# A change to a kernel

A Trainium2 kernel in Tile. Each change is traced through the code before it is run; then its result is given, and at the end why.

## The inputs

From the reference program:

~~~python
D_MODEL = 1024
BATCH = 1
SEQ = 1024
DEPTH = 1
HEAD_DIM = 64
NA_HEADS = 8
NA_WIDTH = NA_HEADS * HEAD_DIM
NA_KH = 8
NA_KW = 16
GRID_W = 64
SWA_Q_HEADS = 8
SWA_KV_HEADS = 2
SWA_WIDTH = SWA_Q_HEADS * HEAD_DIM
SWA_KV_WIDTH = SWA_KV_HEADS * HEAD_DIM
SWA_WINDOW = 128
SWA_BLOCK = 128
ROPE_THETA = 10000.0
MIX_WIDTH = NA_WIDTH + SWA_WIDTH
LN_EPS = 1e-5
MASK_VALUE = -1e30
SECTION_WIDTHS = (NA_WIDTH, NA_WIDTH, NA_WIDTH, NA_WIDTH, SWA_WIDTH, SWA_KV_WIDTH, SWA_KV_WIDTH, SWA_WIDTH)
IN_WIDTH = sum(SECTION_WIDTHS)
SPLIT_POINTS = tuple(sum(SECTION_WIDTHS[:i + 1]) for i in range(len(SECTION_WIDTHS) - 1))
DEEPNORM_ALPHA = (2.0 * DEPTH) ** 0.25
DEEPNORM_BETA = (8.0 * DEPTH) ** -0.25
kernel_name = "hymba_natten_swa_deepnorm_encoder"
_drawn_inputs = setup_inputs
def setup_inputs(seed: int = 0) -> dict:
    key = jax.random.key(seed)
    k_x, k_in, k_rpb, k_sink, k_out, k_g, k_b = jax.random.split(key, 7)
    x = jax.random.normal(k_x, (BATCH, SEQ, D_MODEL), jnp.float32)
    col_scale = jnp.concatenate([
        jnp.ones((2 * NA_WIDTH,), jnp.float32),
        jnp.full((NA_WIDTH,), DEEPNORM_BETA, jnp.float32),
        jnp.ones((NA_WIDTH + SWA_WIDTH + SWA_KV_WIDTH,), jnp.float32),
        jnp.full((SWA_KV_WIDTH,), DEEPNORM_BETA, jnp.float32),
        jnp.ones((SWA_WIDTH,), jnp.float32),
    ])
    w_in = jax.random.normal(k_in, (DEPTH, D_MODEL, IN_WIDTH), jnp.float32) * (D_MODEL ** -0.5) * col_scale
    rel_pos_bias = 0.02 * jax.random.normal(k_rpb, (DEPTH, NA_HEADS, 2 * NA_KH - 1, 2 * NA_KW - 1), jnp.float32)
    sink_logits = 0.5 * jax.random.normal(k_sink, (DEPTH, SWA_Q_HEADS), jnp.float32)
    w_out = jax.random.normal(k_out, (DEPTH, MIX_WIDTH, D_MODEL), jnp.float32) * (MIX_WIDTH ** -0.5) * DEEPNORM_BETA
    ln_gain = 1.0 + 0.02 * jax.random.normal(k_g, (DEPTH, D_MODEL), jnp.float32)
    ln_bias = 0.02 * jax.random.normal(k_b, (DEPTH, D_MODEL), jnp.float32)
    return {"x": x, "w_in": w_in, "rel_pos_bias": rel_pos_bias, "sink_logits": sink_logits,
            "w_out": w_out, "ln_gain": ln_gain, "ln_bias": ln_bias}
def setup_inputs(seed=0):
    import zlib
    import numpy as np
    out = dict(_drawn_inputs(seed))
    spreads = {}
    factors = {'rel_pos_bias': 64.0, 'sink_logits': 64.0, 'ln_gain': 7.316, 'ln_bias': 7.415}
    for name, (base, spread) in spreads.items():
        noise = np.random.default_rng([zlib.crc32(name.encode()), seed]).standard_normal(out[name].shape)
        drawn = base * np.exp(spread * noise) if base else spread * noise
        out[name] = __import__('jax').numpy.asarray(drawn.astype(out[name].dtype))
    for name, factor in factors.items():
        out[name] = (out[name] * factor).astype(out[name].dtype)
    return out
~~~

## The kernel

This version passes the check below. Parts that the changes do not touch are left out, as marked.

~~~python
from contextlib import ExitStack
import concourse.bass as bass
import concourse.tile as tile
from concourse import mybir
from concourse.masks import make_identity
F32 = mybir.dt.float32
F32R = mybir.dt.float32r
F16 = mybir.dt.float16
I32 = mybir.dt.int32
AF = mybir.ActivationFunctionType
ALU = mybir.AluOpType
S = 1024
D = 1024
HD = 64
GW = 64
ROWS = 16
KT = D // 128
ALPHA = 2.0 ** 0.25
# ... lines 19 to 39 stand in the diff
BOFF = (0, NKEY[0], NKEY[0], NKEY[0] + NKEY[1])
BTOT = 2 * (NKEY[0] + NKEY[1] + NKEY[3])
ROPE_PERM = list(range(0, 16)) + list(range(32, 48)) + list(range(16, 32)) + list(range(48, 64))
SWAP = list(range(16, 32)) + list(range(0, 16))
def hybrid_block(ctx, tc, xT, x, wt, wv, wo, bias, sink, gain, lbias, cos, sin, bmask, out):
# ... lines 45 to 51 stand in the diff
    ps2 = ctx.enter_context(tc.tile_pool(name="ps2", bufs=2, space=PS))
    ps1 = ctx.enter_context(tc.tile_pool(name="ps1", bufs=1, space=PS))
    def bank(tag):
        bufs = {"pj": 2, "s": 3, "t": 2, "ot": 1}[tag]
# ... lines 56 to 84 stand in the diff
    class Op:
        def __init__(self, eng, fn, deps, prio):
            self.eng, self.fn, self.deps, self.step = eng, fn, [d for d in deps if d is not None], None
            self.prio, self.born, self.lag = prio, clock["step"], 2 if eng == "sp" else 0
        def emit(self):
            self.fn()
            self.step = -1 if clock["step"] is None else clock["step"]
    def enq(eng, fn, *deps, prio=1):
        op = Op(eng, fn, deps, prio)
        if clock["step"] is None:
            op.emit()
        else:
            queues[eng].append(op)
        return op
    def pop(eng, n, top=1):
        q = queues[eng]
        ready = [op for op in q if op.prio <= top and all(d.step is not None and d.step + d.lag < clock["step"] for d in op.deps)]
        for op in sorted(ready, key=lambda op: op.prio)[:n]:
            q.remove(op)
            op.emit()
    def need(*ops):
        for op in ops:
            if op.step is None:
                need(*op.deps)
                queues[op.eng].remove(op)
                op.emit()
# ... lines 111 to 188 stand in the diff
        live = clock["step"] is not None
        sl = slice(512 * half, 512 * half + 512)
# ... lines 191 to 197 stand in the diff
        o5 = enq(eng, lambda: mul.tensor_add(raw, raw, sw), o3, o4)
        return raw, o1, o5
    def evac(name, half, ps):
        sl = slice(512 * half, 512 * half + 512)
        kind = name.rstrip("0123")
        p = int(name[-1]) if name[-1].isdigit() else 0
        if kind in ("kb", "qb"):
            raw, o1, o5 = rope(ps, half)
            if kind == "kb":
                split_k("b", half, raw, o5)
            else:
                split_q(f"b{p}", half, raw, o5)
            return [o1]
        if kind == "k":
            return split_k(p, half, ps)
        if kind == "q":
            return split_q(p, half, ps)
        e = 4 + p if kind == "zb" else p
# ... lines 216 to 231 stand in the diff
            need(*groups[-2])
        return bank("pj")
    def project(name):
        n = ORDER.index(name)
        w_split(2 * n + 2)
        for half in range(2):
            ps = new_group()
            for k in range(KT):
                if k % 4 == 0:
                    need(w_ops[2 * n + k // 4])
# ... lines 242 to 249 stand in the diff
            groups.append(evac(name, half, ps))
            yield
    fill = []
    def pump_all(names):
        fill.extend(project(n) for n in names)
        pump(10 ** 6)
    def pump(n):
        while n > 0 and fill:
# ... lines 258 to 260 left out
            except StopIteration:
                fill.pop(0)
    with ExitStack() as vctx:
        vp = vctx.enter_context(tc.tile_pool(name="vp", bufs=2))
        vw = vctx.enter_context(tc.tile_pool(name="vw", bufs=1))
        wvh, wvl = [], []
        warm = vp.tile([128, 512], F16, name="warm", bufs=1)
        nc.vector.memset(warm, 0.0)
        ps = bank("ot")
        for _ in range(6):
            nc.tensor.matmul(ps, warm[:, :128], warm, start=True, stop=True)
        def load_x(half, k, cuts=(0, 512)):
            raw = vp.tile([128, 512], F32, tag="xr", name="xraw", bufs=4)
            for a, b in zip(cuts, cuts[1:]):
                nc.sync.dma_start(raw[:, a:b], xT[half, k, :, a:b])
                yield
            for a, b in zip(cuts, cuts[1:]):
                (nc.scalar.copy if len(cuts) == 2 else nc.vector.tensor_copy)(xh[half, k][:, a:b], raw[:, a:b])
                yield
            for a, b in zip(cuts, cuts[1:]):
                nc.vector.tensor_sub(xl[half, k][:, a:b], raw[:, a:b], xh[half, k][:, a:b].bitcast(F32))
                yield
        def load_wv(k, cuts=(0, 640)):
            raw = vp.tile([128, 640], F32, tag="wvr", name="wvraw", bufs=3)
            for a, b in zip(cuts, cuts[1:]):
                nc.sync.dma_start(raw[:, a:b], wv[k, :, a:b])
# ... lines 287 to 289 left out
            wvh.append(h)
            wvl.append(l)
            for a, b in zip(cuts, cuts[1:]):
                nc.scalar.copy(h[:, a:b], raw[:, a:b])
                yield
            for a, b in zip(cuts, cuts[1:]):
                nc.vector.tensor_sub(l[:, a:b], raw[:, a:b], h[:, a:b].bitcast(F32))
                yield
        def interleave(*gens):
            gens = list(gens)
            while gens:
                gens = [g for g in gens if next(g, g) is not g]
        def v_mms(ps, t, a, k, passes=(0, 1, 2)):
            ts = slice(128 * (t % 4), 128 * (t % 4) + 128)
            cs = slice(320 * a, 320 * a + 320)
            for i in passes:
# ... lines 306 to 319 stand in the diff
            first = load_wv(0, (0, 320, 640)), load_x(0, 0, (0, 256, 512))
            for i in (0, 1, 1):
                next(first[i])
            interleave(*first)
            interleave(load_wv(1), load_x(0, 1))
            for k in range(KT):
                if k + 2 < KT:
                    interleave(load_wv(k + 2), load_x(0, k + 2))
# ... lines 328 to 355 stand in the diff
        for i0, i1 in ((0, 4), (4, 5)):
            ps = bank("s")
            for i in range(i0, i1):
                nc.tensor.transpose(ps[:, 128 * (i - i0):128 * (i - i0) + 128], vmax[:, 128 * i:128 * i + 128], identf)
            nc.vector.tensor_reduce(cm[:, i0:i1], ps[:, :128 * (i1 - i0)].rearrange("p (i c) -> p i c", c=128),
                                    axis=mybir.AxisListType.X, op=ALU.max)
        nc.vector.tensor_scalar_max(cm, cm, 2.0 ** -100)
        nc.vector.tensor_scalar(p2.bitcast(I32), cm.bitcast(I32), 0x7F800000, None, op0=ALU.bitwise_and)
        nc.vector.tensor_scalar_mul(ss[:, 1, :], p2, 2.0 ** -14)
        nc.vector.reciprocal(ss[:, 0, :], ss[:, 1, :])
        nc.vector.tensor_scalar_mul(ss[:, 1, :], ss[:, 1, :], 1.0 / PSCALE)
        scr = vw.tile([128, 640], F32, name="scr")
        for i0, i1 in ((0, 4), (4, 5)):
            ps = bank("s")
            for i in range(i0, i1):
                nc.tensor.transpose(ps[:, 128 * (i - i0):128 * (i - i0) + 128],
                                    ss[:, 0, i:i + 1].to_broadcast([128, 128]), identf)
            nc.vector.tensor_copy(scr[:, 128 * i0:128 * i1], ps[:, :128 * (i1 - i0)])
        nc.vector.tensor_copy(vsc[:, 0:4], ss[:, 1, 0:4])
# ... lines 375 to 381 stand in the diff
            nc.vector.tensor_mul(v32[t], v32[t], scr)
            nc.scalar.copy(vt[:, :, 0, :], v3)
            nc.vector.tensor_sub(vt[:, :, 1, :], v3, vt[:, :, 0, :])
            nc.gpsimd.tensor_scalar_mul(vb[:, t], vt[:, 8:10], 1.0)
            nc.sync.dma_start(
                vd[:, 128 * t:128 * t + 128, :].rearrange("q p e -> p q e"),
                vt[:, 0:8].rearrange("p (q h) i e -> p q (h i e)", h=2))
# ... lines 389 to 396 stand in the diff
    def gather_v(p, b):
        w = WINW[b]
        t = ap.tile([128, 4, 256], F16, tag="va", name=f"va{p}_{b}", bufs=5)
        bulk["last"] = bulk["step"]
        nc.sync.dma_start(t[:4 * w], vwin[b][p].rearrange("(g i) (c e) -> (i c) g e", g=4, e=256))
        va[p, b] = t
    def unit_list():
        us = []
        for p in range(4):
            for j in range(2):
                for i in range(8):
                    us.append(("b", p, j, i, i % 2 == 1))
        for p in range(4):
            for j in range(2):
                for b in range(4):
                    for half in range(2):
                        us.append(("a", p, j, (b, half), half == 1))
        return us
    units = unit_list()
    split = [ap.tile([128, 3, 2, 128], F16, name=f"split{i}", bufs=1) for i in range(NSPLIT)]
    sns = [ap.tile([128, 388], F32, name=f"sn{i}", bufs=1) for i in range(2)]
# ... lines 418 to 421 left out
    st = {}
    on = {}
    def geom(u):
        g, p, j, t, _ = u
        if g == "a":
            b, half = t
            w = WINW[b]
            return NKEY[b], [4 * w] * 3
        lo, hi = max(t - 1, 0), min(t + 2, 8)
        return 128 * (hi - lo), [128] * (hi - lo)
    def stage_load(u):
        g, p, j, t, _ = u
        n, _c = geom(u)
        if g == "a":
            b, half = t
            if half == 0 and b != 2:
                bulk["last"] = clock["step"] + 1
# ... lines 439 to 446 stand in the diff
        ps = bank("s")
        if g == "a":
            b, half = t
# ... lines 450 to 456 stand in the diff
            lo = max(t - 1, 0) * 128
            kv = p // 2
            sl = [stks[w, "b", kv][:, lo:lo + n] for w in ("kh", "kl")]
            bias_t = bm[:, 128 if t == 0 else 0:(128 if t == 0 else 0) + n]
            h = 2 * p + j
            init = nsk[:, h:h + 1]
        nc.tensor.matmul(ps[:, :n], q, sl[0], start=True, stop=False)
        nc.tensor.matmul(ps[:, :n], q, sl[1], start=False, stop=True)
        s0 = sns[units.index(u) % 2]
        sn = s0[:, 384 - n:]
# ... lines 467 to 473 stand in the diff
        st[u, "nm"] = nm
    def stage_exp(u):
        n, _c = geom(u)
        m = n + 1 if u[0] == "b" else n
        sn, nm = st.pop((u, "sn")), st.pop((u, "nm"))
        pt = st.pop((u, "ps"))
        k = units.index(u) % 4
        if k == 0:
            st["sm"] = ap.tile([128, 4], F32, tag="sm", name="sm", bufs=4)
        sm = st["sm"]
        st[units.index(u) // 4, "sm"] = sm
        nc.scalar.activation(pt[:, :m], sn[:, :m], AF.Exp, bias=nm, scale=-1.0, accum_out=sm[:, k:k + 1])
        st[u, "p"] = pt
    def stage_tr(u):
        g, p, j, t, _ = u
        n, ch = geom(u)
        pt = st.pop((u, "p"))
        c, m = ch[0], len(ch)
        hl = split[units.index(u) % NSPLIT]
        src = pt[:, :n].rearrange("p (k c) -> p k c", c=c)
        nc.scalar.activation(hl[:, :m, 0, :c], src, AF.Copy, scale=PSCALE)
        nc.vector.scalar_tensor_tensor(hl[:, :m, 1, :c], src, PSCALE, hl[:, :m, 0, :c],
                                       op0=ALU.mult, op1=ALU.subtract)
        tr = ap.tile([128, 6, 128], F16, tag="tr", name="tr", bufs=BH)
        nc.sync.dma_start(tr[:, :2 * m, :], hl[:, :m].rearrange("p k i c -> p (k i c)"), transpose=True)
        st[u, "tr"] = tr
    def quad(q):
        g, p, j, t, _ = units[4 * q]
        return g, p, j, t // 4 if g == "b" else t[0] // 2
    def stage_pv(q):
        ps = st[q, "o"] = bank("t")
        for m in range(4):
            u = units[4 * q + m]
            g, p, j, t, _ = u
            n, ch = geom(u)
            tr = st.pop((u, "tr"))
            c = ch[0]
            mms = []
            for i in range(len(ch)):
                if g == "a":
                    b, half = t
                    v = [va[p, b][:c, i + half, 128 * j + 64 * e:128 * j + 64 * e + 64] for e in range(2)]
# ... lines 516 to 519 left out
            for i, (a, b_) in enumerate(mms):
                nc.tensor.matmul(ps[:, HD * m:HD * m + HD], a, b_, start=(i == 0), stop=(i == len(mms) - 1))
    def stage_on(q):
        g, p, j, h = quad(q)
        ps = st.pop((q, "o"))
        ri = ap.tile([128, 4], F32, tag="ri", name="ri", bufs=4)
        nc.vector.reciprocal(ri, st.pop((q, "sm")))
        if j == 0:
            on[g, p, h] = ap.tile([128, 4, 2, HD], F32, tag="on", name="on", bufs=2)
        nc.vector.tensor_mul(on[g, p, h][:, :, j, :], ps[:, :4 * HD].rearrange("p (m e) -> p m e", e=HD),
                             ri.unsqueeze(2).to_broadcast([128, 4, HD]))
    def stage_ot(q):
# ... lines 532 to 534 left out
        need(*stk_ops.get(f"zb{p}" if g == "b" else f"z{p}", ()))
        ps = bank("ot")
        o = on.pop((g, p, h))
        for i in range(4):
            nc.tensor.transpose(ps[:, 128 * i:128 * i + 128], o[:, i].rearrange("p h e -> p (h e)"), identf)
        if g == "b":
            z = zt[4 + p][:, 512 * h:512 * h + 512]
            nc.vector.scalar_tensor_tensor(z, ps, z_col(4 + p), z, op0=ALU.mult, op1=ALU.mult)
        else:
            for i in range(2):
                b = 2 * h + i
# ... lines 546 to 552 stand in the diff
    def pump_to(u):
        n = 0
        for k, c in enumerate(FILL_N):
            u0, u1 = FILL_AT[k], FILL_AT[k + 1]
            n += int(c * min(max((u - u0) / (u1 - u0), 0), 1))
        pump(n - pumped[0])
# ... lines 559 to 566 stand in the diff
    WO_SEQ = [(e, a) for a in range(2) for e in EO[:4]] + [(e, a) for e in EO[4:] for a in range(2)]
    wo_parts = {}
# ... lines 569 to 582 stand in the diff
            h, l = wo_parts[n]
            eng.tensor_sub(l, wo_raw.pop(n), h.bitcast(F32))
        eng, q = (nc.vector, "dve") if n % 3 == 2 else (nc.gpsimd, "pool")
        hi_eng = "act" if clock["step"] is not None or WO_SEQ[n][1] == 1 else "dve"
        o = enq(hi_eng, hi, load_ops.get(("wo", n)))
        o = enq(q, lo, o)
        wo_ops[n] = o
        if 4 <= n < 7:
# ... lines 591 to 597 stand in the diff
            m_ops[e].append(enq("pool", lambda h=h: nc.gpsimd.tensor_sub(
                ml[e][:, h], zt[e][:, h], mh[e][:, h].bitcast(F32)), o))
    LT, LP = LTT, LPP
    LO = LP + 4
    NU = len(units)
    def out_mms(t, a, ps, es, c=None):
        w = 512 if c is None else 256
        o = 0 if c is None else 256 * c
        ts, cs = slice(128 * t, 128 * t + 128), slice(o, o + w)
        ps = ps[:, o:o + w]
        for e in es:
            n = WO_SEQ.index((e, a))
            if n in wo_ops:
                need(wo_ops[n], *m_ops.get(e, ()))
            woh, wol = wo_parts[n]
            for i, (lh, rh) in enumerate(((mh[e], woh), (mh[e], wol), (ml[e], woh))):
                nc.tensor.matmul(ps, lh[:, ts], rh[:, cs],
                                 start=(e == EO[0] and i == 0), stop=(e == EO[-1] and i == 2))
                yield
    obank = {}
    def out_head(ts, es, tag):
        for t in ts:
            if tag == "pj":
                obank[t, 0] = new_group()
                groups.append([])
            elif tag is not None:
                obank[t, 0] = bank(tag)
        for e in es:
            for t in ts:
                yield from out_mms(t, 0, obank[t, 0], [e])
    def final():
        actx.close()
# ... lines 630 to 640 stand in the diff
                wo_split(n)
        for e in EO[4:]:
            m_split(e, slice(512, S), nc.scalar.copy, nc.vector.tensor_sub)
        gb, bb = zslot("gb"), zslot("bb")
# ... lines 645 to 647 left out
        def x_load(t):
            if t < 8:
                xrs[t] = fp.tile([128, D], F32, tag="xr", name="xr", bufs=NX)
                nc.sync.dma_start(xrs[t], x[t])
        def residual(t, a, ps, c=None):
            if a == 0:
                stats[t] = fp.tile([128, 4, 6], F32, tag="stats", name="stats")
            for k in range(2) if t == 7 and c is None else (c,):
                w = 512 if k is None else 256
                o = 0 if k is None else 256 * k
                xv = xrs[t][:, 512 * a + o:512 * a + o + w]
                nc.vector.scalar_tensor_tensor(xv, xv, ALPHA, ps[:, o:o + w], op0=ALU.mult, op1=ALU.add)
                nc.vector.bn_stats(stats[t][:, a if k is None else 2 * a + k, :], xv)
        def row_stats(t):
            mv = fp.tile([128, 2], F32, tag="mv", name="mv")
            nc.vector.bn_aggr(mv, stats[t][:, :4 if t == 7 else 2, :])
            sd = fp.tile([128, 1], F32, tag="sd", name="sd")
            nc.scalar.activation(sd, mv[:, 1:2], AF.Sqrt, bias=eps)
            return mv, sd
        def row_scale(mv, sd):
            rstd = fp.tile([128, 1], F32, tag="rstd", name="rstd")
            nc.vector.reciprocal(rstd, sd)
            nmr = fp.tile([128, 1], F32, tag="nmr", name="nmr")
            nc.vector.scalar_tensor_tensor(nmr, mv[:, 0:1], -1.0, rstd, op0=ALU.mult, op1=ALU.mult)
            return rstd, nmr
        def norm_last(t):
            ts = slice(128 * t, 128 * t + 128)
            xr = xrs[t]
            mv, sd = row_stats(t)
            h0, h1, h2 = slice(0, 448), slice(448, 736), slice(736, 1024)
            nc.vector.scalar_tensor_tensor(xr[:, h0], xr[:, h0], mv[:, 0:1], gb[:, h0], op0=ALU.subtract, op1=ALU.mult)
            rstd, nmr = row_scale(mv, sd)
            for h in (h2, h1):
                nc.scalar.activation(xr[:, h], xr[:, h], AF.Identity, bias=nmr, scale=rstd)
            nc.vector.scalar_tensor_tensor(xr[:, h0], xr[:, h0], rstd, bb[:, h0], op0=ALU.mult, op1=ALU.add)
            nc.sync.dma_start(out[ts, h0], xr[:, h0])
            for h, eng in ((h2, nc.gpsimd), (h1, nc.vector)):
                eng.tensor_mul(xr[:, h], xr[:, h], gb[:, h])
                eng.tensor_add(xr[:, h], xr[:, h], bb[:, h])
            nc.sync.dma_start(out[ts, h1], xr[:, h1])
            nc.scalar.dma_start(out[ts, h2], xr[:, h2])
        def norm(t):
            ts = slice(128 * t, 128 * t + 128)
            xr = xrs[t]
            mv, sd = row_stats(t)
# ... lines 693 to 703 left out
        def finish(t, a, ps):
            residual(t, a, ps)
            halves.setdefault(t, set()).add(a)
            for n in range(normed[0], t + 1):
                if n < 7 and len(halves.get(n, ())) == 2:
# ... lines 709 to 712 left out
        for t, tag in ((0, "t"), (1, "t"), (2, "ot")):
            obank[t, 1] = bank(tag)
            list(out_mms(t, 1, obank[t, 1], EO[:4]))
        for e in EO[4:]:
            for t, a in sorted(obank):
                list(out_mms(t, a, obank[t, a], [e]))
                if e == EO[-1]:
                    finish(t, a, obank[t, a])
        tags = iter(("pj", "t", "pj", "t", "s", "ot", "s", "s"))
        for t, a in ((3, 1), (4, 1), (5, 0), (5, 1), (6, 0), (6, 1)):
            ps = bank(next(tags))
            list(out_mms(t, a, ps, EO))
            finish(t, a, ps)
        ps = bank(next(tags))
        list(out_mms(7, 0, ps, EO))
        residual(7, 0, ps)
        for c in range(2):
            ps = bank(next(tags) if c == 0 else "pj")
            list(out_mms(7, 1, ps, EO, c))
            residual(7, 1, ps, c)
        norm_last(7)
    fill.extend((out_head((0,), EO[:3], "pj"), out_head((1,), EO[:3], "pj"),
                 out_head((0, 1), EO[3:4], None), out_head((2,), EO[:4], "s"),
                 out_head((3, 4), EO[:4], "s")))
    clock["step"] = 0
    with tc.manual_schedule():
        for i in range(-LD, NU + LO):
# ... lines 740 to 743 left out
            clock["step"] = i
            per, h = divmod(i, 16)
            bulk["step"] = i
            if i in VA_AT:
# ... lines 748 to 754 stand in the diff
            if i in M_AT:
                m_queue(4 + M_AT.index(i))
            if bulk["last"] != i or (queues["sp"] and i - queues["sp"][0].born > 2):
                pop("sp", 1 if i < WO_LD[4] else 3)
            if i < NU:
                u = units[i]
                if u[3] in (0, (0, 0)) and u[2] == 0:
                    need(*stk_ops[f"b{u[1]}" if u[0] == "b" else u[1]])
# ... lines 763 to 768 left out
            if i > Z3_END:
                pop("dve", 1, 0)
# ... lines 771 to 779 left out
            pop("dve", ND if i < M_AT[1] else 2)
            if i < NU:
                stage_exp(units[i])
            pop("act", NA if i < M_AT[0] else 2)
            pop("pool", NP)
            pump_to(i + 1)
        pump(10 ** 6)
        need(*[op for q in queues.values() for op in q])
        clock["step"] = None
        final()
def _host(inputs):
# ... lines 791 to 795 left out
    arr["xT"] = np.ascontiguousarray(x.T.reshape(8, 128, 2, 512).transpose(2, 0, 1, 3))
# ... lines 797 to 811 left out
    bt = np.full((8, 128, BTOT), NEG, np.float32)
    rr, cc = np.divmod(np.arange(128), 16)
    for half in range(2):
# ... lines 815 to 828 left out
    inv = (10000.0 ** (-np.arange(0, 64, 2).astype(np.float64) / 64)).astype(np.float32)
# ... lines 830 to 832 left out
    sg = np.tile(np.repeat([-1.0, 1.0], 16), 2)
    arr["cos"] = np.tile(c[f], (2, 1)).astype(np.float32)
    arr["sin"] = np.tile(s[f] * sg[:, None], (2, 1)).astype(np.float32)
# ... lines 836 to 839 left out
def kernel(**inputs):
# ... lines 841 to 845 left out
    for name in _NAMES:
        a = host[name]
        arrays[f"in_{name}"] = a
        args.append(nc.dram_tensor(f"in_{name}", a.shape, mybir.dt.from_np(a.dtype), kind="ExternalInput").ap())
# ... lines 850 to 854 left out
~~~

## The check

Each version is built for the chip and then run in the instruction-level simulator with its race detector on. The run must end, and the outputs must be finite and agree with the reference within bounds. A version can fail by a data race, a semaphore race, a deadlock, NaN or inf, wrong values, a read of memory that it has not written, or a refusal by the build. The simulator fills memory that was never written with NaN and refuses most reads of bytes that still belong to an earlier tile. Tile gives a tile its slot at its first write; tiles of one tag take their slots in the order in which the code first writes them, while other ready work may be reordered; a deadlock over slots is found when the kernel is built. The race detector takes semaphore waits and drains, with what follows from them, as order. Queue order serves between TensorE's matmuls and transposes, except in the row-tile case below; on another engine it does not order a compute instruction's write after an earlier compute instruction's read, whatever the distance. It also counts as data races, when nothing orders them, two engines on one PSUM bank and 32-partition quadrant, reads included; two matmuls from different row tiles of one tiling mode into one bank and quadrant; and two Pool instructions in which different Q7 cores both read or both write the same 16 partitions, the cores being counted from each operand's start partition. A wait on an engine's compute instruction covers its earlier compute instructions. Most reads of SBUF or PSUM bytes last written under another tensor's name are refused, padding included.

## Change 1, to the kernel above

~~~diff
--- before.py
+++ after.py
@@ -19,21 +19,23 @@
 EPS = 1e-5
 NEG = -1e30
 PSCALE = 2.0 ** 14
+QSCALE = 2.0 ** -23
 LTT, LPP, BP, BH, BR, ND, NA, NX, F1 = 1, 5, 2, 7, 3, 1, 1, 6, 0.2
 NSPLIT, NP = 4, 2
 ORDER = ["zb0", "z0", "zb1", "kb", "qb0", "z1", "qb1", "zb2", "qb2", "k0", "qb3", "zb3", "q0", "k1", "q1",
          "k2", "q2", "z2", "k3", "q3", "z3"]
 NPRO = 6
+NG0 = 4
 FILL = ORDER[NPRO:]
 FILL_AT = [0, 8, 17, 25, 33, 41, 49, 57, 66, 74, 81, 89, 97, 105, 112, 121, 123.5, 126, 128, 131, 136]
-ZTAG = {"z3": "zv", "zb3": "zc", "z2": "zs"}
+ZTAG = {"z3": "zv", "zb3": "zc", "z2": "zs", "zb1": "zd", "zb2": "ze"}
 X1AT = 4
 Z3_END = 119
 VA_AT = [50, 53, 56, 59]
-WO_TAG = ("wr", "wr", "wr", "wh", "wl", "wh", "wl", "wh", "wl")
-M_AT = [105, 112, 115, 120]
-WO_AT = [115, 116, 117, 122, 132, 132, 133, 133]
-WO_LD = [111, 112, 113, 115, 129, 129, 130, 130, 131, 132, 132, 133, 133]
+WO_TAG = ("wr", "wr", "wr", "wr", "wor", "wor", "raw", "raw", "raw")
+M_AT = [105, 112, 118, 120]
+WO_AT = [67, 71, 75, 79, 132, 132, 133, 133]
+WO_LD = [60, 61, 70, 74, 129, 129, 130, 130, 131, 132, 132, 133, 133]
 WIN0 = (0, 8, 24, 40)
 WINW = (24, 32, 32, 24)
 NKEY = tuple(12 * w for w in WINW)
@@ -45,7 +47,7 @@
     nc = tc.nc
     PS = bass.MemoryType.PSUM
     const = ctx.enter_context(tc.tile_pool(name="const", bufs=1))
-    big = ctx.enter_context(tc.tile_pool(name="big", bufs=32))
+    big = ctx.enter_context(tc.tile_pool(name="big", bufs=16))
     wp = ctx.enter_context(tc.tile_pool(name="wp", bufs=3))
     zp = ctx.enter_context(tc.tile_pool(name="zp", bufs=1))
     dram = ctx.enter_context(tc.tile_pool(name="dram", bufs=1, space=bass.MemoryType.DRAM))
@@ -56,29 +58,34 @@
         return (ps1 if bufs == 1 else ps2).tile([128, 512], F32, tag=tag, name=f"ps_{tag}", bufs=bufs)
     vd = dram.tile([4, S, 256], F16, name="vd")
     vwin = [dram.tile([4, ROWS, WINW[b] * 256], F16, name=f"vwin{b}") for b in range(4)]
-    def half_tile(name):
-        return big.tile([128, 512], F32R, tag="big", name=name)
-    xh, xl = {}, {}
+    def pair_tile(name):
+        return big.tile([128, 2, 512], F32R, tag="big", name=name)
+    xh, xl, x16h, x16l = {}, {}, {}, {}
     for half in range(2):
         for k in range(KT):
-            xh[half, k] = half_tile(f"xh{half}{k}")
-            xl[half, k] = half_tile(f"xl{half}{k}")
+            t = pair_tile(f"x{half}{k}")
+            xh[half, k], xl[half, k] = t[:, 0, :], t[:, 1, :]
     zt = {}
     def zslot(name, tag="z"):
-        return zp.tile([128, S], F32, tag=tag, name=name, bufs=5 if tag == "z" else 1)
+        return zp.tile([128, S], F32, tag=tag, name=name, bufs=3 if tag == "z" else 1)
     identf = const.tile([128, 128], F32, name="identf")
     make_identity(nc, identf)
     vb = zp.tile([128, 8, 2, 2, HD], F16, tag="zv", name="vb", bufs=1)
     vsc = const.tile([128, 6], F32, name="vsc")
-    vsch = const.tile([128, 6], F32, name="vsch")
+    vscb = const.tile([128, 6], F32, name="vscb")
+    sc = const.tile([128, 3], F32, name="sc")
+    rs = const.tile([128, 3], F32, name="rs")
+    inv = const.tile([128, 2, 2], F32, name="inv")
+    sg = const.tile([128, 2], F32, name="sg")
+    rsg = const.tile([128, 1], F32, name="rsg")
     bm = const.tile([128, 384], F32, name="bm")
     sk = const.tile([128, 8], F32, name="sk")
     nsk = const.tile([128, 8], F32, name="nsk")
     raws, parts, tiles = {}, {}, {}
     def stk(kind):
         if kind == "q":
-            return tiles["kq"].tile([128, S], F32R, tag="qs", name="qs", bufs=4)
-        return tiles["kq"].tile([128, S], F32R, tag="ks", name="ks", bufs=8)
+            return tiles["kq"].tile([128, S], F16, tag="qs", name="qs", bufs=4)
+        return tiles["kq"].tile([128, S], F16, tag="ks", name="ks", bufs=8)
     ENG = ("act", "dve", "pool", "sp")
     queues = {e: [] for e in ENG}
     clock = {"step": None}
@@ -111,78 +118,74 @@
     NH = 2 * len(ORDER)
     def w_load(m):
         if m < NH:
-            raw = wp.tile([128, 4, 128], F32, tag="wr", name=f"wr{m}", bufs=3)
+            raw = wp.tile([128, 4, 128], F32, tag="wr", name=f"wr{m}", bufs=4)
             nc.sync.dma_start(raw, wt[m // 2, m % 2])
             raws[m] = raw
     def w_split(m):
         if m >= NH:
             return
         def hi():
-            h = wp.tile([128, 4, 128], F32R, tag="wh", name=f"wh{m}")
-            l = wp.tile([128, 4, 128], F32R, tag="wl", name=f"wl{m}")
+            h = wp.tile([128, 4, 128], F16, tag="wh", name=f"wh{m}")
+            l = wp.tile([128, 4, 128], F16, tag="wl", name=f"wl{m}")
             parts[m] = (h, l)
-            nc.scalar.copy(h, raws[m])
+            nc.scalar.activation(h, raws[m], AF.Copy, scale=scale)
         def lo():
             h, l = parts[m]
-            nc.gpsimd.tensor_sub(l, raws.pop(m), h.bitcast(F32))
+            raw = raws.pop(m)
+            nc.gpsimd.tensor_scalar(raw, raw, scale, 1.0, op0=ALU.mult, op1=ALU.mult)
+            nc.gpsimd.tensor_sub(l, raw, h)
+        g = 1 if m < 2 * NG0 else 2
+        scale = sc[:, g:g + 1]
         o = enq("act", hi, load_ops.get(("w", m)))
         o = enq("pool", lo, o)
         w_ops[m] = o
-        load_ops["w", m + 3] = enq("sp", lambda: w_load(m + 3), o)
+        load_ops["w", m + 4] = enq("sp", lambda: w_load(m + 4), o)
     w_ops, stk_ops, load_ops = {}, {}, {}
     stks = {}
+    def own(kind, p, j):
+        if (kind, p, j) not in stks:
+            stks[kind, p, j] = stk(kind)
+        return stks[kind, p, j]
+    def split_hl(h, l, src, scaled):
+        def hi():
+            if scaled:
+                nc.scalar.activation(h(), src, AF.Copy, scale=QSCALE)
+            else:
+                nc.scalar.copy(h(), src)
+        def lo():
+            if scaled:
+                nc.vector.scalar_tensor_tensor(l(), src, QSCALE, h(), op0=ALU.mult, op1=ALU.subtract)
+            else:
+                nc.vector.tensor_sub(l(), src, h())
+        return hi, lo
     def split_q(p, half, src, dep=None):
         sl = slice(512 * half, 512 * half + 512)
-        grid = not isinstance(p, str)
         ops = []
-        def aps(j):
-            if ("q", p, j) not in stks:
-                stks["q", p, j] = stk("q")
-            t = stks["q", p, j]
-            a, o = slice(64 * j, 64 * j + 64), slice(64 - 64 * j, 128 - 64 * j)
-            if grid:
-                hi, lo = (t[r, sl].rearrange("p (b r c) -> p r b c", b=4, r=8) for r in (a, o))
-                return hi, lo, src[a].rearrange("p (r b c) -> p r b c", b=4, r=8)
-            return t[a, sl], t[o, sl], src[a]
-        def hi(j):
-            h, l, v = aps(j)
-            nc.scalar.copy(h, v)
-        def lo(j):
-            h, l, v = aps(j)
-            nc.vector.tensor_sub(l, v, h.bitcast(F32))
         prio = 0 if dep is None else 1
         for j in range(2):
-            o = enq("act", lambda j=j: hi(j), dep, prio=prio)
-            ops.append(enq("dve", lambda j=j: lo(j), o, prio=prio))
+            a, o = slice(64 * j, 64 * j + 64), slice(64 - 64 * j, 128 - 64 * j)
+            hi, lo = split_hl(lambda j=j, a=a: own("q", p, j)[a, sl], lambda j=j, o=o: own("q", p, j)[o, sl],
+                              src[a], dep is None)
+            o1 = enq("act", hi, dep, prio=prio)
+            ops.append(enq("dve", lo, o1, prio=prio))
         stk_ops.setdefault(p, []).extend(ops)
         return ops
     def split_k(p, half, src, dep=None):
         sl = slice(512 * half, 512 * half + 512)
         ops, dup = [], []
-        def aps(j):
-            if ("kh", p, j) not in stks:
-                stks["kh", p, j] = stk("kh")
-                stks["kl", p, j] = stk("kl")
-            return (stks["kh", p, j], stks["kl", p, j],
-                    slice(64 * j, 64 * j + 64), slice(64 - 64 * j, 128 - 64 * j))
-        def hi(j):
-            h, l, a, o = aps(j)
-            nc.scalar.activation(h[a, sl], src[a], AF.Copy, scale=0.125)
-        def lo(j):
-            h, l, a, o = aps(j)
-            nc.vector.scalar_tensor_tensor(l[a, sl], src[a], 0.125, h[a, sl].bitcast(F32),
-                                           op0=ALU.mult, op1=ALU.subtract)
-        def dup_(j, w):
-            h, l, a, o = aps(j)
-            t = (h, l)[w]
-            nc.gpsimd.tensor_copy(t[o, sl], t[a, sl])
         prio = 0 if dep is None else 1
         for j in range(2):
-            o1 = enq("act", lambda j=j: hi(j), dep, prio=prio)
-            o2 = enq("dve", lambda j=j: lo(j), o1, prio=prio)
+            a, o = slice(64 * j, 64 * j + 64), slice(64 - 64 * j, 128 - 64 * j)
+            hi, lo = split_hl(lambda j=j, a=a: own("kh", p, j)[a, sl], lambda j=j, a=a: own("kl", p, j)[a, sl],
+                              src[a], dep is None)
+            def dup_(w, j=j, a=a, o=o):
+                t = own(w, p, j)
+                nc.gpsimd.tensor_copy(t[o, sl], t[a, sl])
+            o1 = enq("act", hi, dep, prio=prio)
+            o2 = enq("dve", lo, o1, prio=prio)
             ops.append(o2)
-            dup.append(enq("pool", lambda j=j: dup_(j, 0), o1))
-            dup.append(enq("pool", lambda j=j: dup_(j, 1), o2))
+            dup.append(enq("pool", lambda d=dup_: d("kh"), o1))
+            dup.append(enq("pool", lambda d=dup_: d("kl"), o2))
         stk_ops.setdefault(p, []).extend(dup)
         return ops
     def rope(ps, half):
@@ -191,7 +194,7 @@
         eng, mul = ("pool", nc.gpsimd) if live else ("dve", nc.vector)
         raw = tiles["ap"].tile([128, 512], F32, tag="va", name="rp_raw", bufs=5)
         sw = tiles["ap"].tile([128, 512], F32, tag="va", name="rp_sw", bufs=5)
-        o1 = enq("act", lambda: nc.scalar.copy(raw, ps), prio=0)
+        o1 = enq("act", lambda: nc.scalar.activation(raw, ps, AF.Copy, scale=QSCALE), prio=0)
         o2 = enq("dve", lambda: nc.vector.stream_shuffle(sw, raw, SWAP), o1)
         o3 = enq(eng, lambda: mul.tensor_mul(raw, raw, tiles["cos"][:, sl]), o2)
         o4 = enq(eng, lambda: mul.tensor_mul(sw, sw, tiles["sin"][:, sl]), o2)
@@ -216,16 +219,16 @@
         if half == 0:
             zt[e] = zslot(f"z{e}", ZTAG.get(name, "z"))
         if name in ORDER[:3]:
-            nc.scalar.activation(zt[e][:, sl], ps, AF.Silu)
+            nc.scalar.activation(zt[e][:, sl], ps, AF.Silu, scale=inv[:, 0, 0:1])
             return []
-        o = enq("act", lambda: nc.scalar.activation(zt[e][:, sl], ps, AF.Tanh, scale=0.5), prio=0)
+        o = enq("act", lambda: nc.scalar.activation(zt[e][:, sl], ps, AF.Tanh, scale=inv[:, 1, 1:2]), prio=0)
         o2 = enq("dve", lambda: nc.vector.scalar_tensor_tensor(
             zt[e][:, sl], zt[e][:, sl], 1.0, ps, op0=ALU.add, op1=ALU.mult), o, prio=0)
         stk_ops.setdefault(name, []).append(o2)
         return [o2]
     def z_col(e):
         c = e if e < 4 else 4 + (e - 4) // 2
-        return (vsc if e in (4, 0, 5) else vsch)[:, c:c + 1]
+        return (vsc if e in (4, 0, 5) else vscb)[:, c:c + 1]
     groups = []
     def new_group():
         if len(groups) >= 2:
@@ -242,8 +245,11 @@
                 h, l = parts[2 * n + k // 4]
                 if half == 1 and k == 4:
                     w_split(2 * n + 3)
-                for i, (a, b) in enumerate(((h, xh), (h, xl), (l, xh))):
-                    nc.tensor.matmul(ps, a[:, k % 4, :], b[half, k],
+                for i, (a, b) in enumerate(((h, x16h), (h, x16l), (l, x16h))):
+                    mv = b[half, k]
+                    if name[0] == "q" and name[1] != "b":
+                        mv = mv.rearrange("p (r b c) -> p b r c", b=4, r=8)
+                    nc.tensor.matmul(ps, a[:, k % 4, :], mv,
                                      start=(k == 0 and i == 0), stop=(k == KT - 1 and i == 2))
                     if not (k == KT - 1 and i == 2):
                         yield
@@ -306,14 +312,69 @@
                 lh, rh = ((xh, wvh), (xl, wvh), (xh, wvl))[i]
                 nc.tensor.matmul(ps[:, :320], lh[t // 4, k][:, ts], rh[k][:, cs],
                                  start=(k == 0 and i == 0), stop=(k == KT - 1 and i == 2))
+        AXX = mybir.AxisListType.X
+        xm = const.tile([128, 16], F32, name="xm")
+        wm = [const.tile([128, n], F32, name=f"wm{n}") for n in (2 * NG0, NH - 2 * NG0)]
+        gm = const.tile([128, 3], F32, name="gm")
+        def x_max(half, k):
+            i = 8 * half + k
+            nc.vector.tensor_reduce(xm[:, i:i + 1], xh[half, k].bitcast(F32), axis=AXX, op=ALU.max,
+                                    apply_absolute_value=True)
+        scans = {}
+        def scan_load(m):
+            scans[m] = vp.tile([128, 512], F32, tag="xr", name="wscan", bufs=4)
+            nc.sync.dma_start(scans[m], wt[m // 2, m % 2].rearrange("p k c -> p (k c)"))
+        def scan(m):
+            g = 0 if m < 2 * NG0 else 1
+            i, t = m - 2 * NG0 * g, scans.pop(m)
+            nc.scalar.activation(t, t, AF.Abs, accum_out=wm[g][:, i:i + 1])
+        def chain(i, src, tag):
+            g = gm[:, i:i + 1]
+            nc.vector.tensor_reduce(g, src, axis=AXX, op=ALU.max)
+            ps = bank(tag)
+            nc.tensor.transpose(ps[:, :128], g.to_broadcast([128, 128]), identf)
+            nc.vector.tensor_reduce(g, ps[:, :128], axis=AXX, op=ALU.max)
+            nc.vector.tensor_scalar_max(g, g, 2.0 ** -16)
+            nc.vector.tensor_scalar(g.bitcast(I32), g.bitcast(I32), 0x7F800000, None, op0=ALU.bitwise_and)
+            nc.vector.tensor_scalar_mul(rs[:, i:i + 1], g, 2.0 ** -14)
+            nc.vector.reciprocal(sc[:, i:i + 1], rs[:, i:i + 1])
+            if i > 0:
+                for c, f in ((0, 1.0), (1, 0.5)):
+                    nc.vector.tensor_scalar(inv[:, i - 1, c:c + 1], rs[:, i:i + 1], rs[:, 0:1], f,
+                                            op0=ALU.mult, op1=ALU.mult)
+        x2raw = {}
+        x2 = [(h, k) for h in range(2) for k in range(KT)]
+        def x2_load(j):
+            if j < len(x2):
+                x2raw[j] = vp.tile([128, 512], F32, tag="xr", name="xraw2", bufs=4)
+                nc.sync.dma_start(x2raw[j], xT[x2[j]])
+        def x16_part(j):
+            half, k = x2[j]
+            raw = x2raw.pop(j)
+            if k % 2 == 0:
+                t = big.tile([128, 2, 2, 512], F16, tag="big", name=f"xf{half}{k}")
+                for i in range(2):
+                    x16h[half, k + i], x16l[half, k + i] = t[:, i, 0, :], t[:, i, 1, :]
+            h, l = x16h[half, k], x16l[half, k]
+            nc.scalar.activation(h, raw, AF.Copy, scale=sc[:, 0:1])
+            if k in (1, 3, 5):
+                nc.gpsimd.tensor_scalar(raw, raw, sc[:, 0:1], 1.0, op0=ALU.mult, op1=ALU.mult)
+                nc.gpsimd.tensor_sub(l, raw, h)
+            else:
+                nc.vector.scalar_tensor_tensor(l, raw, sc[:, 0:1], h, op0=ALU.mult, op1=ALU.subtract)
         v32 = [vw.tile([128, 640], F32, name=f"v32_{t}") for t in range(8)]
         vmax = vw.tile([128, 640], F32, name="vmax")
         nc.vector.memset(vmax, 0.0)
         def v_out(ps, t, a):
             cs = slice(320 * a, 320 * a + 320)
             nc.scalar.copy(v32[t][:, cs], ps[:, :320])
-            nc.vector.scalar_tensor_tensor(vmax[:, cs], v32[t][:, cs], -1.0, vmax[:, cs], op0=ALU.mult, op1=ALU.max)
-            nc.vector.tensor_max(vmax[:, cs], vmax[:, cs], v32[t][:, cs])
+            maxima.append((t, cs))
+        maxima = []
+        def v_max(n):
+            for t, cs in maxima[:n]:
+                nc.vector.scalar_tensor_tensor(vmax[:, cs], v32[t][:, cs], -1.0, vmax[:, cs], op0=ALU.mult, op1=ALU.max)
+                nc.vector.tensor_max(vmax[:, cs], vmax[:, cs], v32[t][:, cs])
+            del maxima[:n]
         tags = ("pj", "pj", "s", "s", "t", "t", "s", "ot")
         banks = [bank(t) for t in tags]
         with tc.manual_schedule():
@@ -328,28 +389,61 @@
                 if k >= X1AT:
                     interleave(load_x(1, 2 * (k - X1AT)))
                     interleave(load_x(1, 2 * (k - X1AT) + 1))
+                    x_max(0, k - X1AT)
                 for ps in ([0], [1], [2]) if k == 0 else ([0, 1, 2],):
                     for a in range(2):
                         for t in range(4):
                             v_mms(banks[2 * t + a], t, a, k, ps)
-            for m in range(3):
-                w_load(m)
-            w_split(0)
-            w_split(1)
-            for nm, src, tag in (("cos", cos, "zc"), ("sin", sin, "zs")):
-                tiles[nm] = zslot(nm, tag)
-                nc.sync.dma_start(tiles[nm], src)
             nc.sync.dma_start(bm, bmask)
             nc.sync.dma_start(sk, sink)
-            nc.vector.tensor_scalar_mul(nsk, sk, -1.0)
+            for m in range(4):
+                scan_load(m)
             for i in range(8):
                 v_out(banks[i], i // 2, i % 2)
+            for k in range(4, KT):
+                x_max(0, k)
+            for k in range(KT):
+                x_max(1, k)
             for i in range(8):
                 ps = bank(tags[i])
                 for k in range(KT):
                     v_mms(ps, 4 + i // 2, i % 2, k)
                 v_out(ps, 4 + i // 2, i % 2)
+                if i < 2:
+                    for m in range(4 * i, 4 * i + 4):
+                        scan(m)
+                        if i == 0:
+                            scan_load(m + 4)
+                        else:
+                            x2_load(m - 4)
+                if i == 1:
+                    chain(0, xm, "ot")
+                if 2 <= i < 6:
+                    for j in range(4 * (i - 2), 4 * (i - 2) + 4):
+                        x16_part(j)
+                        x2_load(j + 4)
+                if i == 2:
+                    for m in range(4):
+                        w_load(m)
+                if i == 3:
+                    chain(1, wm[0], "ot")
+                if i == 4:
+                    w_split(0)
+                    w_split(1)
+                if i == 5:
+                    for nm, src, tag in (("cos", cos, "zc"), ("sin", sin, "zs")):
+                        tiles[nm] = zslot(nm, tag)
+                        nc.sync.dma_start(tiles[nm], src)
+                    nc.vector.tensor_scalar_mul(nsk, sk, -1.0)
+                if i > 1:
+                    v_max(3)
+        for m in range(2 * NG0, 2 * NG0 + 4):
+            scan_load(m)
         pump_all(["zb0"])
+        for m in range(2 * NG0, NH):
+            scan(m)
+            if m + 4 < NH:
+                scan_load(m + 4)
         cm = vw.tile([128, 5], F32, name="cm")
         p2 = vw.tile([128, 5], F32, name="p2")
         ss = vw.tile([128, 2, 5], F32, name="ss")
@@ -375,7 +469,6 @@
         for j in range(2):
             for d in range(2):
                 nc.vector.tensor_copy(vsc[64 * d:64 * d + 64, 4 + j:5 + j], ss[64 * j:64 * j + 64, 1, 4:5])
-        nc.vector.tensor_scalar_mul(vsch, vsc, 0.5)
         for t in range(8):
             vt = vp.tile([128, 10, 2, HD], F16, tag="vt", name=f"vt{t}", bufs=3)
             v3 = v32[t].rearrange("p (h e) -> p h e", e=HD)
@@ -389,8 +482,9 @@
         for b in range(4):
             nc.sync.dma_start(vwin[b], vd.rearrange("q (r c) e -> q r (c e)", c=GW)[
                 :, :, 256 * WIN0[b]:256 * (WIN0[b] + WINW[b])])
-    tiles["kq"] = ctx.enter_context(tc.tile_pool(name="kq", bufs=4, reuse_waits="tile"))
+    rawp = ctx.enter_context(tc.tile_pool(name="rawp", bufs=3, reuse_waits="tile"))
     actx = ExitStack()
+    tiles["kq"] = actx.enter_context(tc.tile_pool(name="kq", bufs=4, reuse_waits="tile"))
     ap = actx.enter_context(tc.tile_pool(name="ap", bufs=3, reuse_waits="tile"))
     tiles["ap"] = ap
     va = {}
@@ -439,8 +533,11 @@
                 bt = ap.tile([128, 2, 384], F32, tag="bs", name="bias", bufs=BR)
                 o = 2 * BOFF[b]
                 nc.sync.dma_start(bt[:, :, :n], bias[2 * p + j, :, o:o + 2 * n].rearrange("p (h n) -> p h n", h=2))
-                st["bias"] = bt
-            st[u, "b"] = st["bias"][:, half, :n]
+                bv = bt[:, :, :n]
+                op = enq("pool", lambda: nc.gpsimd.tensor_scalar(bv, bv, rsg, -1.0, op0=ALU.mult, op1=ALU.mult),
+                         prio=0)
+                st["bias"] = bt, op
+            st[u, "b"] = st["bias"][0][:, half, :n], st["bias"][1]
     def stage_qk(u):
         g, p, j, t, _ = u
         n, _c = geom(u)
@@ -450,7 +547,8 @@
             q = stks["q", p, j][:, 512 * half + 128 * b:512 * half + 128 * b + 128]
             sl = [stks[w, p, j].rearrange("p (r c) -> p r c", c=GW)[
                 :, 4 * half:4 * half + 12, WIN0[b]:WIN0[b] + WINW[b]] for w in ("kh", "kl")]
-            bias_t = st.pop((u, "b"))
+            bias_t, op = st.pop((u, "b"))
+            need(op)
             init = 3e38
         else:
             q = stks["q", f"b{p}", j][:, 128 * t:128 * t + 128]
@@ -467,7 +565,8 @@
         if g == "b" and t < 2:
             nc.vector.tensor_copy(s0[:, 384:385], nsk[:, h:h + 1])
         nm = ap.tile([128, 1], F32, tag="nm", name="nm", bufs=6)
-        nc.vector.tensor_tensor_reduce(sn[:, :n], ps[:, :n], bias_t, -1.0, init,
+        c = 0 if g == "b" else 1
+        nc.vector.tensor_tensor_reduce(sn[:, :n], ps[:, :n], bias_t, sg[:, c:c + 1], init,
                                        op0=ALU.add, op1=ALU.min, accum_out=nm)
         st[u, "sn"] = sn
         st[u, "ps"] = ps
@@ -546,7 +645,14 @@
                 z = zt[p].rearrange("p (r c) -> p r c", c=GW)[:, :, 16 * b:16 * b + 16]
                 src = ps[:, 256 * i:256 * i + 256].rearrange("p (r c) -> p r c", c=16)
                 nc.vector.scalar_tensor_tensor(z, src, z_col(p), z, op0=ALU.mult, op1=ALU.mult)
-    pump_all(ORDER[1:NPRO])
+    pump_all(ORDER[1:NG0 - 1])
+    chain(2, wm[1], "ot")
+    nc.vector.tensor_scalar(vscb, vsc, inv[:, 1, 1:2], None, op0=ALU.mult)
+    for c in range(2):
+        nc.vector.tensor_scalar(sg[:, c:c + 1], inv[:, c, 0:1], inv[:, 1, 0:1], -0.125 / QSCALE ** 2,
+                                op0=ALU.mult, op1=ALU.mult)
+    nc.vector.reciprocal(rsg, sg[:, 1:2])
+    pump_all(ORDER[NG0 - 1:NPRO])
     fill.extend(project(n) for n in FILL)
     FILL_N = [48] * len(FILL) + [9, 9, 6, 12, 24]
     pumped = [0]
@@ -559,8 +665,9 @@
         pumped[0] = max(n, pumped[0])
     mh, ml = {}, {}
     EO = (4, 5, 6, 7, 0, 1, 2, 3)
-    def m_alloc(e, pair):
-        mh[e], ml[e] = (stk(pair) for _ in range(2))
+    def m_alloc(e, pool):
+        tag, bufs = ("big", 16) if pool is big else ("m", 8)
+        mh[e], ml[e] = (pool.tile([128, S], F32R, tag=tag, name=f"m{e}", bufs=bufs) for _ in range(2))
     def m_split(e, sl, hi, lo):
         hi(mh[e][:, sl], zt[e][:, sl])
         lo(ml[e][:, sl], zt[e][:, sl], mh[e][:, sl].bitcast(F32))
@@ -569,14 +676,22 @@
     wo_raw = {}
     def wo_load(n):
         if n < 16:
-            raw = wp.tile([128, 512], F32, tag=WO_TAG[n % 9], name=f"wor{n}", bufs=3)
+            tag = "wor" if n < 4 else WO_TAG[(n - 4) % 9]
+            pool, bufs = (rawp, 3) if tag == "raw" else (wp, {"wr": 4, "wor": 2}[tag])
+            raw = pool.tile([128, 512], F32, tag=tag, name=f"wor{n}", bufs=bufs)
             e, a = WO_SEQ[n]
             nc.sync.dma_start(raw, wo[e, :, 512 * a:512 * a + 512])
             wo_raw[n] = raw
     wo_ops = {}
     def wo_split(n):
         def hi():
-            wo_parts[n] = [half_tile(f"wo{w}{n}") for w in "hl"]
+            if n < 8:
+                t = pair_tile(f"wo{n}")
+            elif n < 13:
+                t = tiles["fp"].tile([128, 2, 512], F32R, tag="wo", name=f"wo{n}", bufs=5)
+            else:
+                t = zp.tile([128, 2, 512], F32R, tag=("zc", "zd", "ze")[n - 13], name=f"wo{n}", bufs=1)
+            wo_parts[n] = [t[:, 0, :], t[:, 1, :]]
             copy = nc.scalar.copy if hi_eng == "act" else nc.vector.tensor_copy
             copy(wo_parts[n][0], wo_raw[n])
         def lo():
@@ -591,7 +706,7 @@
             load_ops["wo", n + 9] = enq("sp", lambda: wo_load(n + 9), o)
     m_ops = {}
     def m_queue(e):
-        m_alloc(e, "q" if e == 6 else "k")
+        m_alloc(e, big)
         m_ops[e] = []
         for h in (slice(0, 512), slice(512, S)):
             o = enq("act", lambda h=h: nc.scalar.copy(mh[e][:, h], zt[e][:, h]))
@@ -630,11 +745,9 @@
         fp = ctx.enter_context(tc.tile_pool(name="fp", bufs=2, reuse_waits="tile"))
         eps = fp.tile([128, 1], F32, name="eps", bufs=1)
         nc.vector.memset(eps, EPS)
-        m_alloc(0, "k")
-        m_alloc(1, "q")
-        for e in (2, 3):
-            mh[e] = fp.tile([128, S], F32R, name=f"mh{e}", bufs=1)
-            ml[e] = fp.tile([128, S], F32R, name=f"ml{e}", bufs=1)
+        tiles["fp"] = fp
+        for e in EO[4:]:
+            m_alloc(e, fp)
         for e in EO[4:]:
             m_split(e, slice(0, 512), nc.scalar.copy, nc.vector.tensor_sub)
             for n in (WO_SEQ.index((e, 0)), WO_SEQ.index((e, 1))):
@@ -748,7 +861,7 @@
                 gather_v(0, VA_AT.index(i))
             for n in range(len(WO_LD)):
                 if WO_LD[n] == i:
-                    load_ops["wo", n] = enq("sp", lambda n=n: wo_load(n), w_ops.get(NH - 3 + n), wo_ops.get(n - 9))
+                    load_ops["wo", n] = enq("sp", lambda n=n: wo_load(n), w_ops.get(NH - 8 + n) if 4 <= n < 8 else None, wo_ops.get(n - 2 if n < 4 else n - 9))
             for n in range(len(WO_AT)):
                 if WO_AT[n] == i:
                     wo_split(n)
~~~

### Trace

1. Hunks in order.
 - Constants: QSCALE, NG0, ZTAG adds zd and ze, WO_TAG, M_AT, WO_AT and WO_LD move.
 - `big` goes from 32 slots of 2 KiB to 16 of 4 KiB; each x pair is one tile. Tag z goes from 5 to 3 slots. New const tiles sc, rs, inv, sg, rsg, vscb. q and k stacks become F16.
 - w_load has 4 slots; w_split scales to F16. split_q and split_k are rewritten, rope scales, the gates scale, and the q moving operand is permuted.
 - V phase: x_max, scan, chain, x16_part, and vmax deferred into v_max.
 - `rawp` is new, and `kq` moves under `actx`. Bias is scaled on Pool. The QK reduce takes `sg`. Output weights and m tiles move to big, fp and zp.

2. Do the x16 tiles get slots? The 16 x tiles fill all 16 slots. x16 makes 8 tiles, one per even k, each 2*2*512*2 = 4096 bytes, the slot size. They are written at i = 2..5. Half 0 of x is last read by the first eight V groups and by `x_max(0, k)`, k = 0..3 inside the loop and 4..7 after it, all written before i = 2. That frees 8 slots. If slots rotate instead, the eighth first-written x tile is x10 (order 00..06, 10), so ACT would wait for the i = 7 matmuls. Those need bank "ot", freed by chain(1) at i = 3, and i = 6 needs an "s" bank freed by much earlier v_out copies. No cycle either way.

3. Later users of `big`: wo 0..3 (steps 67 to 79) take 4, m4 at 105 takes 2, m5 at 112 takes 2. With 8 live x16 tiles that is 16, full. m6 at 118 needs two more. z3 is FILL index 14, pumped from 112 to 121, 48 yields, the first 24 on half 0. By the end of step 117 int(48*6/9) = 32 are out, so half 0's four x16 tiles have had their last read issued. m6 and m7 (120) take those four. wo 4..7 at 132 and 133 take half 1's four. The count is exactly 16. ACT waiting there depends only on z3 matmuls whose weight splits were forced earlier by `need(w_ops[...])`. No deadlock.

4. Is every statistic written before it is read? xm: 16 columns, 4 + 4 + 8 calls. wm[0]: scan m = 0..7 at i = 0, 1. wm[1]: m = 8..41, 34 columns, scanned inside vctx. Loads run four ahead in tag xr (4 slots), and `x2_load` continues with j = 0..3 at i = 1 and j + 4 afterwards, guarded by `j < len(x2)`.
 chain(0) follows i = 1 and x16 starts at i = 2. chain(1) is at i = 3, w_split(0) at i = 4. The first group 2 split is w 8, reached in project kb through `w_split(2 * n + 2)` with n = 3. `pump_all(ORDER[1:NG0 - 1])` runs only z0 and zb1, whose splits end at 7; then chain(2); then kb. Closed.

5. Does deferring the vmax update lose a tile? Entries start at 8 and each i adds one. From i = 2, `v_max(3)` leaves 8, 6, 4, 2, 0, 0 after its calls. All 16 are folded before the vmax transposes.

6. Scales. rs is exactly 1/sc, both powers of two. inv[:, 0] serves names n < 4, inv[:, 1] the rest. Silu names are ORDER[:3], all n < 4, with inv[:, 0, 0:1]. The tanh gates are n >= 4: tanh takes 0.5*inv1, and the leftover factor 0.5*inv1 is in vscb, chosen by z_col for all but e = 4, 0, 5. kb is n = 3, so the b scores carry inv0*inv1 and the a scores inv1*inv1, as `sg` has them, with -0.125/QSCALE**2 replacing the 0.125 removed from K.
 Bias is multiplied by -rsg, so sg*bias' = -bias. bm is left unscaled, but it holds a large negative mask, and sg is of order -0.125, so it still removes keys. nsk enters after the scale, as before.

7. Does F16 overflow? x maximum near 4.9 gives power 4, sc0 = 2^12, products below 2^15. The weight scan sums rather than takes a maximum; the sum bounds every element, near 14, so sc = 2^11 and weights stay small. Products near 2^23 times QSCALE return q and k to ordinary size. High plus low keeps about 22 bits. Closed for range and accuracy.

8. q permutation: `p (r b c) -> p b r c` with 8*4*16 = 512 makes the PSUM columns run (b r c), the order that the removed code wrote into the stack and that `512 * half + 128 * b` reads. split_q and split_k capture j, a and o by default arguments, and `own` allocates under the same key for every user. In the low-part subtract both inputs start at partition a.

9. Bias on Pool: in-place `tensor_scalar` on SBUF, legal for Pool. `need(op)` in stage_qk traces it before the DVE read; Tile then orders DMA, Pool and DVE. `bv` is local to each call. Pool may wait on the bias DMA, whose slot waits on older units; the load distance LD is in left-out lines, so that depth cannot be formed. Nothing printed makes a cycle.

10. Output weights. n < 4 use "wor" (2 slots): n = 2 at 70 depends on wo_ops[0], made at 67; n = 3 at 74 on wo_ops[1], made at 71. n = 4..7 reuse "wr", depending on w_ops[38..41], the last four. n = 8, 9 are wor, 10..12 raw, 13..15 wr after wo 4..6. Their split tiles: 8..12 in fp (5 slots), 13..15 in zc, zd, ze, whose owners zb3, zb1, zb2 are consumed by m_queue. gb and bb find two of three z slots, zb0's and z0's, because `m_split` of e = 0 precedes them.

11. Space per partition: big unchanged at 64 KiB; wp 8 + 6 + 4 = 18, as before; zp 12 + 20 = 32, as before; kq falls from 48 to 24 and rawp adds 6. In final, kq's 48 plus 16 for m tiles become 6 + 32 + 20 = 58, against 64. No growth there.

12. Operand legality. ACTIVATE takes scale as a [128,1] pointer, which the Trainium skill states. On the QK reduce, scale and init are both [P,1] pointers for group b; the Vector page allows two pointer scalars of one dtype, and both are float32. Whether the builder's reduce accepts a pointer as scale is not shown; this is the main open point.

13. Weighing: no fault was found. The riskiest access is m6's write into big at step 118, closed by the 32 z3 yields already issued, which exceed 24. The remaining doubt is builder acceptance of the pointer scale. The forecast is that the version passes.

Verdict before the run: it passes the check (chance of passing: 75 in 100).

### Result

The version passed the check. It also gave the right result on a Trainium2 chip.

## Why change 1 passed

A near version read memory that it had not written, or went out of bounds:

~~~text
RuntimeError: Attempt to read data for sbuf tensor sc_104 (id: 26) accessed memory that's uninitialized
~~~

From that version to this one:

~~~diff
--- before.py
+++ after.py
@@ -646,5 +646,5 @@
                 src = ps[:, 256 * i:256 * i + 256].rearrange("p (r c) -> p r c", c=16)
                 nc.vector.scalar_tensor_tensor(z, src, z_col(p), z, op0=ALU.mult, op1=ALU.mult)
-    pump_all(ORDER[1:NG0])
+    pump_all(ORDER[1:NG0 - 1])
     chain(2, wm[1], "ot")
     nc.vector.tensor_scalar(vscb, vsc, inv[:, 1, 1:2], None, op0=ALU.mult)
@@ -653,5 +653,5 @@
                                 op0=ALU.mult, op1=ALU.mult)
     nc.vector.reciprocal(rsg, sg[:, 1:2])
-    pump_all(ORDER[NG0:NPRO])
+    pump_all(ORDER[NG0 - 1:NPRO])
     fill.extend(project(n) for n in FILL)
     FILL_N = [48] * len(FILL) + [9, 9, 6, 12, 24]
~~~

The place where it could most easily break is the first use of the third scale. `g = 1 if m < 2 * NG0 else 2` makes every split from m = 8 on read `sc[:, 2:3]`, which `chain(2, wm[1], "ot")` writes. `project` splits one name ahead: `w_split(2 * n + 2)` and `w_split(2 * n + 3)`. kb is n = 3. Its own weights are 6 and 7, in group 1, but projecting it splits 8 and 9. At this point `clock["step"]` is None, so `enq` emits each split at once.

`pump_all(ORDER[1:NG0 - 1])` projects z0 and zb1, whose splits are 4 to 7, and stops before kb. The chain follows, then `pump_all(ORDER[NG0 - 1:NPRO])` begins with kb.

The near version ran `ORDER[1:NG0]`, which includes kb. Splits 8 and 9 then read column 2 of `sc` before anything had written it. The message names `sc_104` as uninitialized. It does not name the instruction; likely it is the ACTIVATE of split 8.

The deciding rule is the check's refusal of a read of memory never written, shown by the message; the order comes from the code.

The trace in hindsight. Step 4 decided it: the first group 2 split is w 8, reached in kb, and `pump_all(ORDER[1:NG0 - 1])` ends at split 7. That is exactly where the near version fails. The recounts agree: 34 scan columns, 32 yields by the end of step 117 against 24 on half 0, vmax leftovers 8, 6, 4, 2, 0, 0, and 58 against 64 KiB in `final`. Step 13 named m6's write as the riskiest access; the near run puts the risk at `sc`, which step 4 had already closed. The pass settles step 12's doubt: the builder takes `sg[:, c:c + 1]` as the reduce's scale. Step 9 left the bias load distance open in left-out lines, and step 7 estimated the input maxima.

To carry over. When a scale is computed in groups and the weight splits run one name ahead of the projection, find the first split that reads each group's scale, not the first projection that uses its weights, and check that the scale is written before it.
